# A change to a kernel

A Trainium2 kernel in Tile for eight cores. Each change is traced through the code before it is run; then its result is given, and at the end why.

## The inputs

From the reference program:

~~~python
D_MODEL = 1024
BATCH = 1
SEQ = 128
DEPTH = 1
DEC_BATCH = 1
DEC_SEQ = 512
PAST_LEN = 256
GRID_W = 64
POS_BASE = 10000.0
EPS = 1e-6
HG_HEADS = 4
HG_DK = 128
HG_DV = 128
HG_WIDTH = HG_HEADS * HG_DV
HG_CHUNK = 16
SG_GROUPS = 4
SG_WIDTH = 512
SG_GROUP_DIM = SG_WIDTH // SG_GROUPS
SG_CHUNK = 128
POOL_WINDOWS = (2, 4, 8, 16)
POOL_WIDTH = 512
POOL_GROUP_DIM = POOL_WIDTH // len(POOL_WINDOWS)
N_BRANCH = 3
IN_COLS = 5 * HG_WIDTH + 2 * SG_WIDTH + POOL_WIDTH + N_BRANCH * D_MODEL
D_FF = 2816
CONV_WIDTH = 3
N_MOD = 6
kernel_name = "hybrid_hgrn2_sgmlp_pool_diffusion_step"
_drawn_inputs = setup_float32
def setup_float32(seed: int = 0) -> dict:
    key = jax.random.key(0)
    ks = jax.random.split(key, 32)
    f32 = jnp.float32
    nrm = lambda k, shape, s: jax.random.normal(k, shape, f32) * s
    D = D_MODEL
    return {
        'x_prompt': nrm(ks[0], (BATCH, SEQ, D), 1.0),
        'x_sample': nrm(ks[1], (DEC_BATCH, DEC_SEQ, D), 1.0),
        'c': nrm(ks[2], (DEC_BATCH, D), 1.0),
        'state_hgrn': nrm(ks[3], (DEC_BATCH, DEPTH, 2, HG_HEADS, HG_DK, HG_DV), 0.5),
        'c_ctx': nrm(ks[4], (D,), 1.0),
        'norm_mix': 1.0 + nrm(ks[5], (DEPTH, D), 0.05),
        'norm_ffn': 1.0 + nrm(ks[6], (DEPTH, D), 0.05),
        'w_ada': nrm(ks[7], (DEPTH, D, N_MOD * D), 0.5 * D ** -0.5),
        'b_ada': nrm(ks[8], (DEPTH, N_MOD * D), 0.02),
        'w_in': nrm(ks[9], (DEPTH, D, IN_COLS), D ** -0.5),
        'lb_logits': nrm(ks[10], (DEPTH, 2, HG_WIDTH), 0.5),
        'hg_norm': 1.0 + nrm(ks[11], (DEPTH, HG_DV), 0.05),
        'w_branch_hg': nrm(ks[12], (DEPTH, HG_WIDTH, D), HG_WIDTH ** -0.5),
        'w_branch_sg': nrm(ks[13], (DEPTH, SG_WIDTH, D), SG_WIDTH ** -0.5),
        'w_branch_pool': nrm(ks[14], (DEPTH, POOL_WIDTH, D), POOL_WIDTH ** -0.5),
        'w_out': nrm(ks[15], (DEPTH, D, D), D ** -0.5),
        'sg_norm': 1.0 + nrm(ks[16], (DEPTH, SG_WIDTH), 0.05),
        'sg_w': nrm(ks[17], (DEPTH, SG_GROUPS, SG_CHUNK, SG_CHUNK), SG_CHUNK ** -0.5),
        'sg_b': 1.0 + nrm(ks[18], (DEPTH, SG_GROUPS, SG_CHUNK), 0.1),
        'pool_w': nrm(ks[19], (DEPTH, len(POOL_WINDOWS), POOL_GROUP_DIM, POOL_GROUP_DIM), POOL_GROUP_DIM ** -0.5),
        'pool_scale': 1.0 + nrm(ks[20], (DEPTH, POOL_WIDTH), 0.1),
        'ffn_up': nrm(ks[21], (DEPTH, D, 2 * D_FF), D ** -0.5),
        'ffn_conv_w': nrm(ks[22], (DEPTH, CONV_WIDTH, 2 * D_FF), CONV_WIDTH ** -0.5),
        'ffn_conv_b': nrm(ks[23], (DEPTH, 2 * D_FF), 0.02),
        'ffn_down': nrm(ks[24], (DEPTH, D_FF, D), D_FF ** -0.5),
        'final_norm': 1.0 + nrm(ks[25], (D,), 0.05),
    }
def setup_float32(seed=0):
    import zlib
    import numpy as np
    out = dict(_drawn_inputs(seed))
    spreads = {}
    factors = {'state_hgrn': 25.202,
     'norm_ffn': 4.078,
     'hg_norm': 8.0,
     'sg_norm': 8.0,
     'sg_b': 5.271,
     'pool_scale': 4.014,
     'ffn_conv_b': 8.0}
    for name, (base, spread) in spreads.items():
        noise = np.random.default_rng([zlib.crc32(name.encode()), seed]).standard_normal(out[name].shape)
        drawn = base * np.exp(spread * noise) if base else spread * noise
        out[name] = __import__('jax').numpy.asarray(drawn.astype(out[name].dtype))
    for name, factor in factors.items():
        out[name] = (out[name] * factor).astype(out[name].dtype)
    return out
def setup_inputs():
    return {k: jnp.asarray(v).astype(jnp.bfloat16) for k, v in setup_float32(0).items()}
~~~

## The kernel

This version passes the check below. Parts that the changes do not touch are left out, as marked.

~~~python
import numpy as np
import ml_dtypes
import concourse.bass as bass
from concourse import mybir
F32 = mybir.dt.float32
BF = mybir.dt.bfloat16
U16 = mybir.dt.uint16
AF = mybir.ActivationFunctionType
ALU = mybir.AluOpType
G8 = [list(range(8))]
D = 1024
EPS = 1e-6
NLEV = 7
def input_shard_spec():
    return {}
def _consts():
    bf = ml_dtypes.bfloat16
    t = np.arange(128)
    s_, t_ = np.meshgrid(t, t, indexing="ij")
    T = np.zeros((NLEV + 2, 128, 128), np.float32)
    M = np.zeros((6, 128, 32), np.uint16)
    for lv in range(NLEV):
        B = 128 >> lv
        m = (t_ // B) * B + B // 2 - 1
        right = (t_ % B) >= B // 2
        T[lv] = np.where(right, (s_ > m) & (s_ <= t_), (s_ > t_) & (s_ <= m))
    T[NLEV] = s_ <= t_
    T[NLEV + 1] = s_ > t_
    u, v = np.meshgrid(np.arange(32), np.arange(32), indexing="ij")
    for n, B in enumerate((32, 16, 8, 4, 2)):
        M[n] = np.tile((u // B == v // B) & (u % B < B // 2) & (v % B >= B // 2), (4, 1))
    M[5] = np.tile(u == v, (4, 1))
# ... lines 33 to 41 left out
    for c in range(8):
        d, w = c % 2, (2, 4, 8, 16)[c // 2]
        def full(n):
            a = np.zeros((n, n), np.float32)
            for q in range(n):
                lo, hi = max(q - w // 2, 0), min(q + w // 2, n)
                a[lo:hi, q] = 1.0 / (hi - lo)
                a[q, q] -= 1.0
            return a
# ... lines 51 to 59 left out
        per.append(np.concatenate(cols, axis=1))
    return np.stack(per).astype(np.uint16), pos
def kernel(tc, ins, outs):
# ... lines 63 to 65 left out
    c_pos = nc.inline_tensor(pos)
    c_id = nc.inline_tensor(np.eye(128).astype(ml_dtypes.bfloat16))
    sp = nc.sync.partition_id()
    vp = nc.vector.partition_id()
    V, A, P, T = nc.vector, nc.scalar, nc.gpsimd, nc.tensor
    NT, NM = (NLEV + 2) * 128, 6 * 32
    SET6 = "natural_log_exp_and_others"
    def dep(a, b, sync=False):
        tc.add_manual_dep(a.ins, b.ins.name, mybir.DependencyInfo(
            mybir.DependencyClass.Sync if sync else mybir.DependencyClass.NoSync, mybir.DependencyReason.DATA),
            reason="order")
    last = {}
    def load(out, in_, after=None, eng=None):
        eng = eng or nc.sync
        i = eng.dma_start(out=out, in_=in_)
        if id(eng) in last:
            dep(i, last[id(eng)])
        last[id(eng)] = i
        if after is not None:
            dep(i, after, True)
        return i
    import contextlib
    st = contextlib.ExitStack()
    with st:
        cp = st.enter_context(tc.sbuf_pool(name="const", bufs=1))
        wp = st.enter_context(tc.sbuf_pool(name="wts", bufs=1))
        wk = st.enter_context(tc.sbuf_pool(name="work", bufs=1))
        swb = contextlib.ExitStack()
        wb = swb.enter_context(tc.sbuf_pool(name="wbr", bufs=1))
        sq_st = contextlib.ExitStack()
        p0 = sq_st.enter_context(tc.sbuf_pool(name="p0", bufs=1))
        pre6 = A.preload_act_table_set(SET6)
        xo = p0.tile([80, D], BF, name="xo")
        pos_t = p0.tile([80, D], BF, name="pos_t")
        rowsA = cp.tile([16, 128], BF, name="rowsA")
        idt = cp.tile([128, 128], BF, name="idt")
        load(rowsA[0:8, :], ins["c_ctx"].rearrange("(a b) -> a b", b=128), eng=nc.scalar)
        load(rowsA[8:16, :], ins["c"][0].rearrange("(a b) -> a b", b=128), eng=nc.scalar)
        load(idt[:], c_id[:, :], eng=nc.scalar)
        load(xo[0:64, :], ins["x_sample"][0].rearrange("(j r i) d -> r j i d", j=4, r=8)[
            bass.ds(sp, 1), :, :, :].rearrange("a j i d -> (a j) i d"))
        load(xo[64:80, :], ins["x_prompt"][0][bass.ds(sp * 16, 16), :])
        load(pos_t[:], c_pos[bass.ds(sp, 1), :, :].rearrange("a p f -> p (a f)"))
        wada_v = ins["w_ada"][0].rearrange("(k p) c -> p k c", p=128)
        wadaA = wp.tile([128, 8, 256], BF, name="wadaA")
        load(wadaA[:], wada_v[:, :, bass.ds(sp * 256, 256)])
        badaA = cp.tile([1, 256], BF, name="badaA")
        load(badaA[:], ins["b_ada"][:, bass.ds(sp * 256, 256)])
        rows = cp.tile([64, 128], BF, name="rows")
        RO = {}
        r0 = 0
        for nm, ap, n in (("nmix", ins["norm_mix"][0], 8),
                          ("nffn", ins["norm_ffn"][0], 8), ("fin", ins["final_norm"], 8),
                          ("psc", ins["pool_scale"][0], 4), ("hgn", ins["hg_norm"][0], 1)):
            load(rows[r0:r0 + n, :], ap.rearrange("(a b) -> a b", b=128), eng=nc.scalar)
            RO[nm] = r0
            r0 += n
        NR = r0
        win = ins["w_in"][0].rearrange("(k p) c -> p k c", p=128)
        wf = wp.tile([128, 8, 128], BF, name="wf")
        wq = wp.tile([128, 8, 128], BF, name="wq")
        wi = wp.tile([128, 8, 320], BF, name="wi")
        wg = wp.tile([128, 8, 512], BF, name="wg")
        hs = sp // 2
        ds_ = sp % 2
        load(wf[:], win[:, :, bass.ds(hs * 128 + ds_ * 512 + 512, 128)])
        CA = cp.tile([128, NT + NM + 128 + 768], U16, name="CA")
# ... lines 133 to 138 left out
        ones = cp.tile([128, 128], BF, name="ones")
        V.memset(ones[:], 1.0)
        eps = cp.tile([128, 1], F32, name="eps")
        V.memset(eps[:], EPS)
        def gather(src, dst, pat="R p f -> S p R f"):
            with tc.collective(replica_groups=G8, shared_outs=[dst], sems=1) as cc:
                inc = cc.remote_dma_broadcast_einops(dst, src, remote_sem=cc.sems[0], repeat=pat)
                cc.wait_inc(cc.sems[0], inc, acquire=[dst])
        def a2a(src, dst, pat="R p S f -> S p R f"):
            with tc.collective(replica_groups=G8, shared_outs=[dst], sems=1) as cc:
                inc = cc.remote_dma_broadcast_einops(dst, src, remote_sem=cc.sems[0], rearrange=pat)
                cc.wait_inc(cc.sems[0], inc, acquire=[dst])
        def bc(ap, n):
            return ap.unsqueeze(2).to_broadcast([ap.shape[0], ap.shape[1], n])
        vec = cp.tile([128, 64], F32, name="vec")
        hT_own = None
        xT = wk.tile([128, 8, 80], F32, name="xT")
        hT = wk.tile([128, 8, 640], BF, name="hT", tag="hT")
        cw = cp.tile([128, 6, 4], F32, name="cw")
        wsT = cp.tile([128, 128], BF, name="wsT")
        bcol = cp.tile([128, 1], F32, name="bcol")
        modA = wk.tile([128, 2, 8, 2], F32, name="modA")
        modB = wk.tile([128, 4, 8, 2], F32, name="modB")
        sc = wk.tile([128, 8, 2], BF, name="sc")
        A1 = wk.tile([128, 8, 2], F32, name="A1")
        xf = p0.tile([80, D], F32, name="xf")
        xgs = [p0.tile([128, 8, 4, 80], BF, name=f"xg{h}") for h in range(2)]
        with tc.psum_pool(name="ps0", bufs=1) as ps0:
            pr = ps0.tile([128, 16], BF, name="pr")
            T.transpose(pr[:], rowsA[:], idt[:16, :16])
            vc = wk.tile([128, 16], F32, name="vc")
            ivc = V.tensor_copy(vc[:], pr[:])
            ec = wk.tile([128, 16], F32, name="ec")
            i0 = A.activation(ec[:], vc[:], AF.Exp, scale=-1.0)
            dep(i0, pre6)
            V.tensor_scalar(ec[:], ec[:], float(2.0 ** 60), None, op0=ALU.min)
            A.activation(ec[:], ec[:], AF.Ln, bias=1.0)
            A.activation(ec[:], ec[:], AF.Exp, scale=-1.0)
            V.tensor_tensor(sc[:], vc[:].rearrange("p (s k) -> p k s", s=2),
                            ec[:].rearrange("p (s k) -> p k s", s=2), op=ALU.mult)
            ixf = V.tensor_tensor(xf[:], xo[:], pos_t[:], op=ALU.add)
            dep(ixf, ivc)
            sq = p0.tile([80, D], BF, name="sq")
            ss = wk.tile([80, 1], F32, name="ss")
            i0 = A.activation(sq[:], xf[:], AF.Square, accum_out=ss[:])
            A.activation(ss[:], ss[:], AF.Ln, scale=1.0 / D, bias=eps[:80, :])
            A.activation(ss[:], ss[:], AF.Exp, scale=-0.5)
            xh = p0.tile([80, D], BF, name="xh")
            xhT = wk.tile([128, 8, 80], BF, name="xhT")
            pm = ps0.tile([128, 2, 2], F32, name="pm")
            for m in range(2):
                for k in range(8):
                    T.matmul(pm[:, m, :], lhsT=wadaA[:, k, m * 128:m * 128 + 128], rhs=sc[:, k, :], start=k == 0, stop=False)
                T.matmul(pm[:, m, :], lhsT=badaA[:, m * 128:m * 128 + 128], rhs=ones[0:1, 0:2], start=False, stop=True)
            mod_own = wk.tile([128, 4], F32, name="mod_own")
            V.tensor_copy(mod_own[:], pm[:].rearrange("p m s -> p (m s)"))
            gather(mod_own[:], modA[:].rearrange("p t (r f) s -> p (t r) (f s)", r=4))
            for h in range(2):
                V.tensor_scalar(xh[:, h * 512:h * 512 + 512], xf[:, h * 512:h * 512 + 512], ss[:], None, op0=ALU.mult)
                px = ps0.tile([128, 4, 80], BF, name=f"px{h}")
                for k in range(4):
                    ipx = T.transpose(px[:, k, :], xh[:, (h * 4 + k) * 128:(h * 4 + k + 1) * 128], idt[:80, :80])
                ixh = V.tensor_copy(xhT[:, h * 4:h * 4 + 4, :], px[:])
                gather(xhT[:, h * 4:h * 4 + 4, :].rearrange("p k t -> p (k t)"), xgs[h][:].rearrange("p r k t -> p r (k t)"))
            pv = ps0.tile([128, 64], BF, name="pv")
            i_ = T.transpose(pv[:, :NR], rows[:NR, :], idt[:NR, :NR])
            dep(i_, ipx)
            ivec = V.tensor_copy(vec[:, :NR], pv[:, :NR])
            dep(ivec, ixh)
            V.scalar_tensor_tensor(A1[:], modA[:, 1], 1.0, bc(vec[:, RO["nmix"]:RO["nmix"] + 8], 2), op0=ALU.add, op1=ALU.mult)
            mods_i = []
            for k in range(8):
                xg = xgs[k // 4]
                mod_i = V.tensor_scalar(hT[:, k, 0:512].rearrange("p (j r i) -> p r j i", j=4, r=8),
                                        xg[:, :, k % 4, 0:64].rearrange("p r (j i) -> p r j i", j=4),
                                        A1[:, k, 1:2], modA[:, 0, k, 1:2], op0=ALU.mult, op1=ALU.add)
                mods_i.append(mod_i)
                A.activation(hT[:, k, 512:640].rearrange("p (r i) -> p r i", r=8), xg[:, :, k % 4, 64:80],
                             AF.Identity, scale=A1[:, k, 0:1], bias=modA[:, 0, k, 0:1])
            load(CA[:, 0:NT + NM + 128], c_all[bass.ds(sp, 1), :, 0:NT + NM + 128].rearrange("a p f -> p (a f)"), after=mods_i[1])
            for k_, off in enumerate((2560, 3072, 3584)):
                load(wi[:, :, 128 + 64 * k_:192 + 64 * k_], win[:, :, bass.ds(sp * 64 + off, 64)])
            s0 = cp.tile([128, 128], BF, name="s0")
# ... lines 222 to 227 left out
            wadaB = wp.tile([128, 8, 512], BF, name="wadaB")
            load(wadaB[:], wada_v[:, :, bass.ds(sp * 512 + 2048, 512)])
            badaB = cp.tile([1, 512], BF, name="badaB")
            load(badaB[:], ins["b_ada"][:, bass.ds(sp * 512 + 2048, 512)])
            sgw = cp.tile([128, 128], BF, name="sgw")
            load(sgw[:], ins["sg_w"][0][bass.ds(hs, 1), :, :].rearrange("a t s -> t (a s)"))
            rows2 = cp.tile([1, 128], BF, name="rows2")
            load(rows2[:], ins["sg_b"][0][bass.ds(hs, 1), :])
            vgain = cp.tile([128, 64], BF, name="vgain")
            load(vgain[:], ins["sg_norm"][0][bass.ds(sp * 64, 64)].partition_broadcast(128))
            crows = cp.tile([4, 704], BF, name="crows")
            cwv = ins["ffn_conv_w"][0].rearrange("w (a c) -> w a c", a=2)
            load(crows[0:3, :].rearrange("w (a c) -> w a c", a=2), cwv[:, :, bass.ds(sp * 352, 352)])
            load(crows[3:4, :].rearrange("w (a c) -> w a c", a=2),
                 ins["ffn_conv_b"].rearrange("w (a c) -> w a c", a=2)[:, :, bass.ds(sp * 352, 352)])
            xb = p0.tile([80, D], BF, name="xb")
            P.tensor_copy(xb[:], xf[:])
            px2 = ps0.tile([128, 8, 80], BF, name="px2")
            for k in range(8):
                i_ = T.transpose(px2[:, k, :], xb[:, k * 128:(k + 1) * 128], idt[:80, :80])
                dep(i_, ipx)
            A.activation(xT[:], px2[:], AF.Copy)
        sq_st.close()
        s2 = contextlib.ExitStack()
        p2 = s2.enter_context(tc.sbuf_pool(name="p2", bufs=1, reuse_waits="tile"))
        o_snd = wk.tile([128, 8, 80], BF, name="o_snd")
        o_rcv = wk.tile([128, 8, 80], BF, name="o_rcv")
        sg_snd = wk.tile([64, 8, 80], BF, name="sg_snd")
        sg_rcv = wk.tile([64, 8, 80], BF, name="sg_rcv")
        pz_snd = wk.tile([128, 8, 2, 80], BF, name="pz_snd")
        pz_rcv = wk.tile([128, 8, 2, 80], BF, name="pz_rcv")
        P.memset(pz_snd[64:128, :, 1, :], 0.0)
        g_snd = wk.tile([128, 3, 8, 80], BF, name="g_snd")
        thg = wk.tile([128, 3, 8, 80], BF, name="thg")
        hgate = wk.tile([128, 4, 80], F32, name="hgate")
        merged = wk.tile([128, 8, 80], BF, name="merged")
        A2 = wk.tile([128, 8, 2], F32, name="A2")
        wsg = wb.tile([64, 8, D], BF, name="wsg")
        wpl = wb.tile([64, 8, 128], BF, name="wpl")
        wbp = wb.tile([128, 4, D], BF, name="wbp")
        wbh = wb.tile([128, 4, D], BF, name="wbh")
        wo = wb.tile([128, 8, D], BF, name="wo")
        wu = wp.tile([128, 8, 2, 352], BF, name="wu")
        wd = wp.tile([128, 3, D], BF, name="wd")
        with tc.psum_pool(name="psX", bufs=1) as psX, tc.psum_pool(name="psB", bufs=2) as psB:
            zf = psX.tile([128, 5, 128], F32, name="zf", tag="x")
            zqs = psB.tile([128, 512], F32, name="zqs", tag="f")
            zqp = psB.tile([128, 128], F32, name="zqp", tag="f")
            prev = None
            for h in range(2):
                for k in range(h * 4, h * 4 + 4):
                    for i_ in (T.matmul(zqs[:], lhsT=wq[:, k, :], rhs=hT[:, k, 0:512], start=k == 0, stop=k == 7),
                               T.matmul(zqp[:], lhsT=wq[:, k, :], rhs=hT[:, k, 512:640], start=k == 0, stop=k == 7)):
                        if prev is not None:
                            dep(i_, prev)
                        prev = i_
                for k in range(h * 4, h * 4 + 4):
                    for j in range(5):
# ... lines 286 to 289 left out
            eq = p2.tile([128, 640], F32, name="eq")
# ... lines 291 to 293 left out
            e = p2.tile([128, 5, 128], F32, name="e")
# ... lines 295 to 298 left out
            L = p2.tile([128, 5, 128], F32, name="L")
            A.activation(L[:], e[:], AF.Ln, bias=1.0)
            Lb = p2.tile([128, 5, 128], BF, name="Lb")
            iLb = V.tensor_copy(Lb[:], L[:])
            f = p2.tile([128, 5, 128], F32, name="f")
            A.activation(f[:], L[:], AF.Exp, scale=-1.0)
            ktok = p2.tile([128, 5, 128], BF, name="ktok")
            V.tensor_tensor(ktok[:], e[:], f[:], op=ALU.mult)
            A.activation(eq[:], eq[:], AF.Exp, scale=-1.0)
            PM = p2.tile([128, 2, 640], BF, name="PM")
            q1 = vp % 2
            def slot(e_, lo, hi):
                return PM[:, bass.ds(e_, 1), lo:hi].rearrange("p a t -> p (a t)")
            for src, lo, hi in ((zqs, 0, 512), (zqp, 512, 640)):
                V.scalar_tensor_tensor(slot(1 - q1, lo, hi), src[:], float(128 ** -0.5), eq[:, lo:hi], op0=ALU.mult, op1=ALU.mult)
            pk = psB.tile([128, 5, 128], BF, name="pk", tag="w")
# ... lines 315 to 317 left out
            Eall = p2.tile([128, NLEV + 1, 640], BF, name="Eall")
            Ev = []
            for l0, l1 in ((0, 4), (4, 8)):
                Dp = psB.tile([128, 4, 128], F32, name="Dp", tag="d")
# ... lines 322 to 327 left out
            Wc = p2.tile([128, 5, 32], BF, name="Wc")
            V.memset(Wc[:], 0.0)
            def blocks(dst, g0, g1):
                for j in range(5):
                    for b in range(4):
                        c0 = j * 128 + b * 32
                        T.matmul(dst[b * 32:b * 32 + 32, j, :], lhsT=g0[:, c0:c0 + 32], rhs=g1[:, c0:c0 + 32], start=True, stop=True)
            X = psX.tile([128, 5, 128], F32, name="X", tag="x")
            for lv in range(NLEV):
                B = 128 >> lv
                Dp = psB.tile([128, 4, 128], F32, name="Dp", tag="d")
                for j in range(4):
                    T.matmul(Dp[:, j, :], lhsT=Lb[:, j, :], rhs=Tt[:, lv, :], start=True, stop=True)
                E = Eall[:, lv, :]
# ... lines 342 to 352 left out
                else:
                    W = psB.tile([128, 5, 32], F32, name="W", tag="w")
                    blocks(W, Gt, Gt)
                    V.copy_predicated(Wc[:], Mt[:, lv - 2, :].unsqueeze(1).to_broadcast([128, 5, 32]), W[:])
                if lv == 1:
                    Dp = psB.tile([128, 4, 128], F32, name="Dp", tag="d")
                    for j in range(4):
                        T.matmul(Dp[:, j, :], lhsT=Tt[:, NLEV + 1, :], rhs=Lb[:, j, :], start=True, stop=True)
                    kend = p2.tile([128, 5, 128], BF, name="kend")
                    A.activation(Eall[:, NLEV, 0:512], Dp[:].rearrange("p j t -> p (j t)"), AF.Exp, scale=-1.0)
                    V.tensor_tensor(kend[:].rearrange("p j t -> p (j t)"), Eall[:, NLEV, :], ktok[:].rearrange("p j t -> p (j t)"), op=ALU.mult)
                    pdc = psB.tile([128, 5, 2], F32, name="pdc", tag="w")
                    for j in range(5):
                        T.matmul(pdc[:, j, :], lhsT=Lb[:, j, :], rhs=ones[:, 0:2], start=True, stop=True)
                    dec = p2.tile([128, 10], F32, name="dec")
                    A.activation(dec[:], pdc[:].rearrange("p j s -> p (j s)"), AF.Exp, scale=-1.0)
                if lv == 4:
                    Dp = psB.tile([128, 4, 128], F32, name="Dp", tag="d")
                    for j in range(4):
                        T.matmul(Dp[:, j, :], lhsT=Lb[:, j, :], rhs=Tt[:, NLEV, :], start=True, stop=True)
                    qpre = p2.tile([128, 4, 128], BF, name="qpre")
                    A.activation(qpre[:], Dp[:], AF.Exp, scale=-1.0)
                    V.tensor_tensor(qpre[:].rearrange("p j t -> p (j t)"), qpre[:].rearrange("p j t -> p (j t)"), slot(1 - q1, 0, 512), op=ALU.mult)
                if lv == 2:
                    W = psB.tile([128, 5, 32], F32, name="W", tag="w")
                    blocks(W, PM[:, 0, :], PM[:, 1, :])
                    V.copy_predicated(Wc[:], Mt[:, 5, :].unsqueeze(1).to_broadcast([128, 5, 32]), W[:])
                    Ssb = p2.tile([128, 5, 128], BF, name="Ssb")
# ... lines 381 to 383 left out
            itok = p2.tile([128, 5, 128], BF, name="itok")
            ztok = p2.tile([128, 5, 192], BF, name="ztok")
            for j0, j1 in ((0, 4), (4, 5)):
                zi = psB.tile([128, 4, 128], F32, name="zi", tag="f")
# ... lines 388 to 391 left out
            for j0, j1 in ((0, 2), (2, 4), (4, 5)):
                zi = psB.tile([128, 2, 192], F32, name="zu", tag="f")
# ... lines 394 to 397 left out
            U = psB.tile([128, 4, 128], F32, name="U", tag="d")
            for j in range(4):
                T.matmul(U[:, j, :], lhsT=kend[:, j, :], rhs=itok[:, j, :], start=True, stop=True)
            Up = psB.tile([128, 128], F32, name="Up", tag="w")
            T.matmul(Up[:], lhsT=kend[:, 4, :], rhs=itok[:, 4, :], start=True, stop=True)
            Sall = p2.tile([128, 4, 128], F32, name="Sall")
            tp = [q1 * 3, q1 + 1, 2 - q1, q1 * (-3) + 3]
            def dsl(t, e_):
                return t[:, bass.ds(e_, 1), :].rearrange("p a v -> p (a v)")
            i_ = V.tensor_copy(dsl(Sall, tp[0]), s0[:])
# ... lines 408 to 411 left out
            Sb = p2.tile([128, 4, 128], BF, name="Sb")
            V.tensor_copy(Sb[:], Sall[:])
            oT = psX.tile([128, 5, 128], F32, name="oT", tag="x")
# ... lines 415 to 419 left out
            sfin = wk.tile([128, 128], BF, name="sfin")
            V.tensor_copy(sfin[:], Up[:])
            uv = p2.tile([128, 5, 128], BF, name="uv")
# ... lines 423 to 426 left out
            vsq = p2.tile([128, 5, 64], F32, name="vsq")
            V.tensor_tensor(vsq[:], uv[:, :, 64:128], uv[:, :, 64:128], op=ALU.mult)
            vss = p2.tile([128, 5], F32, name="vss")
            V.tensor_reduce(vss[:], vsq[:], axis=mybir.AxisListType.X, op=ALU.add)
            vssa = p2.tile([128, 8, 5], F32, name="vssa")
            gather(vss[:], vssa[:])
            a2a(o_snd[:], o_rcv[:])
            pws = psB.tile([128, 128], BF, name="pws", tag="w")
            T.transpose(pws[:], sgw[:], idt[:])
            V.tensor_copy(wsT[:], pws[:])
            pb = psB.tile([128, 2], F32, name="pb", tag="w")
            T.matmul(pb[:], lhsT=rows2[:], rhs=ones[0:1, 0:2], start=True, stop=True)
            V.tensor_copy(bcol[:], pb[:, 0:1])
            ppl = psX.tile([64, 5, 128], F32, name="ppl", tag="x")
# ... lines 441 to 449 left out
            def gate_matmul(m):
                zs = psB.tile([128, 512], F32, name="zs", tag="d")
                zp = psB.tile([128, 128], F32, name="zp", tag="f")
                for k in range(8):
                    lw = wg[:, k, m * 128:(m + 1) * 128]
                    T.matmul(zs[:], lhsT=lw, rhs=hT[:, k, 0:512], start=k == 0, stop=k == 7)
                    T.matmul(zp[:], lhsT=lw, rhs=hT[:, k, 512:640], start=k == 0, stop=k == 7)
                tg = p2.tile([128, 640], F32, name="tg", bufs=2)
                i_ = A.activation(tg[:, 0:512], zs[:], AF.Exp, scale=-1.0)
                dep(i_, pre6)
                i_ = A.activation(tg[:, 512:640], zp[:], AF.Exp, scale=-1.0)
                dep(i_, pre6)
                tgs.append(i_)
                V.tensor_scalar(tg[:], tg[:], float(2.0 ** 60), None, op0=ALU.min)
                A.activation(tg[:], tg[:], AF.Ln, bias=1.0)
                return zs, zp, tg
            def spread(t):
                return (t[:, 0:512].rearrange("p (j r i) -> p j r i", j=4, r=8), t[:, 512:640].rearrange("p (r i) -> p r i", r=8))
            tgs = []
            zs, zp, tg = gate_matmul(3)
            A.activation(tg[:], tg[:], AF.Exp, scale=-1.0)
            tv, tpv = spread(tg)
            V.tensor_tensor(pz_snd[:, :, 0, 0:64].rearrange("p r (j i) -> p j r i", j=4), tv,
                            zs[:].rearrange("p (j r i) -> p j r i", j=4, r=8), op=ALU.mult)
            V.tensor_tensor(pz_snd[:, :, 0, 64:80], tpv, zp[:].rearrange("p (r i) -> p r i", r=8), op=ALU.mult)
            a2a(pz_snd[:].rearrange("p r m t -> p r (m t)"), pz_rcv[:].rearrange("p r m t -> p r (m t)"))
            for m in (2, 0, 1):
                zs, zp, tg = gate_matmul(m)
                tv, tpv = spread(tg)
                A.activation(g_snd[:, m, :, 0:64].rearrange("p r (j i) -> p j r i", j=4), tv, AF.Exp, scale=-1.0)
                A.activation(g_snd[:, m, :, 64:80], tpv, AF.Exp, scale=-1.0)
                a2a(g_snd[:, m], thg[:, m])
            vr = p2.tile([128, 5], F32, name="vr")
            V.tensor_reduce(vr[:], vssa[:].rearrange("p r j -> p j r"), axis=mybir.AxisListType.X, op=ALU.add)
            i0 = A.activation(vr[:], vr[:], AF.Ln, scale=1.0 / 512, bias=eps[:])
            dep(i0, pre6)
            A.activation(vr[:], vr[:], AF.Exp, scale=-0.5)
            vn = p2.tile([128, 5, 64], BF, name="vn")
            for j in range(5):
                V.scalar_tensor_tensor(vn[:, j, :], uv[:, j, 64:128], vr[:, j:j + 1], vgain[:], op0=ALU.mult, op1=ALU.mult)
            pmx = psB.tile([128, 320], F32, name="pmx", tag="w")
            T.matmul(pmx[:], lhsT=wsT[:], rhs=vn[:].rearrange("p j c -> p (j c)"), start=True, stop=True)
            osg = p2.tile([128, 5, 64], BF, name="osg")
            V.scalar_tensor_tensor(osg[:], pmx[:].rearrange("p (j c) -> p j c", j=5), bcol[:], uv[:, :, 0:64], op0=ALU.add, op1=ALU.mult)
            psg = psB.tile([64, 5, 128], BF, name="psg", tag="w")
            for j in range(5):
                T.transpose(psg[:, j, :], osg[:, j, :], idt[:])
            V.tensor_copy(sg_snd[:].rearrange("p r (j i) -> p j r i", j=5), psg[:].rearrange("p j (r i) -> p j r i", r=8))
            a2a(sg_snd[:], sg_rcv[:])
            pmB = psB.tile([128, 4, 2], F32, name="pmB", tag="f")
            for m in range(4):
                for k in range(8):
                    T.matmul(pmB[:, m, :], lhsT=wadaB[:, k, m * 128:m * 128 + 128], rhs=sc[:, k, :], start=k == 0, stop=False)
                T.matmul(pmB[:, m, :], lhsT=badaB[:, m * 128:m * 128 + 128], rhs=ones[0:1, 0:2], start=False, stop=True)
            modB_own = wk.tile([128, 8], F32, name="modB_own")
            V.tensor_copy(modB_own[:], pmB[:].rearrange("p m s -> p (m s)"))
            gather(modB_own[:], modB[:].rearrange("p t (r f) s -> p (t r) (f s)", r=2))
            V.scalar_tensor_tensor(A2[:], modB[:, 2], 1.0, bc(vec[:, RO["nffn"]:RO["nffn"] + 8], 2), op0=ALU.add, op1=ALU.mult)
            pc = psB.tile([128, 6, 4], BF, name="pc", tag="f")
            for a in range(2):
# ... lines 510 to 515 left out
            hh = wk.tile([128, 1], F32, name="hh")
# ... lines 517 to 532 left out
        sall = wk.tile([128, 8, 128], BF, name="sall")
        gather(sfin[:], sall[:])
        CH = ((0, 48), (48, 80))
        x1c = [wk.tile([128, 8, hi - lo], F32, name=f"x1{n}") for n, (lo, hi) in enumerate(((0, 49), (48, 80)))]
        h2c = [wk.tile([128, 8, hi - lo], BF, name=f"h2o{n}") for n, (lo, hi) in enumerate(((0, 49), (48, 80)))]
        h2g = [wk.tile([128, 8, 8, hi - lo], BF, name=f"h2g{n}") for n, (lo, hi) in enumerate(((0, 49), (48, 80)))]
        with tc.psum_pool(name="psC", bufs=2) as psC:
            pp1 = psC.tile([128, 4, 80], F32, name="pp1", tag="s")
# ... lines 541 to 543 left out
            pool_o = p3.tile([128, 4, 80], BF, name="pool_o")
            V.tensor_tensor(pool_o[:], pp1[:], bc(vec[:, RO["psc"]:RO["psc"] + 4], 80), op=ALU.mult)
            macc = p3.tile([128, 2, 320], BF, name="macc")
            def branch(gi, kt, lhs, rhs):
                pb_ = psC.tile([128, 2, 512], F32, name="pb_", tag="big", bufs=3)
                for b in range(2):
                    for m in range(4):
                        for k in range(kt):
                            M_ = b * 4 + m
                            T.matmul(pb_[:, b, m * 80:(m + 1) * 80], lhsT=lhs(k, M_), rhs=rhs(k), start=k == 0, stop=k == kt - 1)
                th = thg[:, gi].rearrange("p (b m) t -> p b (m t)", b=2)
                return pb_[:, :, 0:320], th
            pbp, th = branch(2, 4, lambda k, m: wbp[:, k, m * 128:(m + 1) * 128], lambda k: pool_o[:, k, :])
            paces = [V.tensor_tensor(macc[:], th, pbp, op=ALU.mult)]
            osum = p3.tile([128, 4, 80], F32, name="osum")
            ov = o_rcv[:].rearrange("p (h e) t -> p h e t", e=2)
            V.tensor_tensor(osum[:], ov[:, :, 0, :], ov[:, :, 1, :], op=ALU.add)
            osq = p3.tile([128, 320], BF, name="osq")
            A.activation(osq[:], osum[:].rearrange("p h t -> p (h t)"), AF.Square)
            pss = psC.tile([128, 320], F32, name="pss", tag="s")
            T.matmul(pss[:], lhsT=ones[:], rhs=osq[:], start=True, stop=True)
            ors = p3.tile([128, 320], F32, name="ors")
# ... lines 566 to 568 left out
            on = p3.tile([128, 4, 80], BF, name="on")
            V.tensor_tensor(on[:].rearrange("p h t -> p (h t)"), osum[:].rearrange("p h t -> p (h t)"), ors[:], op=ALU.mult)
            pbh, th = branch(0, 4, lambda k, m: wbh[:, k, m * 128:(m + 1) * 128], lambda k: on[:, k, :])
            mt = p3.tile([128, 2, 320], BF, name="mt")
# ... lines 573 to 581 left out
            po = [psC.tile([128, 4, 80], F32, name=f"po{b}", tag="s") for b in range(2)]
# ... lines 583 to 586 left out
            for n, (lo, hi) in enumerate(((0, 49), (48, 80))):
# ... lines 588 to 594 left out
                sq_ = p3.tile([128, 8, w], BF, name=f"sqa{n}")
                A.activation(sq_[:], x1[:], AF.Square)
                p_ = psC.tile([128, w], F32, name=f"pa{n}", tag="s")
                for k in range(8):
                    laststat = T.matmul(p_[:], lhsT=ones[:], rhs=sq_[:, k, :], start=k == 0, stop=k == 7)
                r_ = p3.tile([128, w], F32, name=f"ra{n}")
                A.activation(r_[:], p_[:], AF.Ln, scale=1.0 / D, bias=eps[:])
                lastexp = A.activation(r_[:], r_[:], AF.Exp, scale=-0.5)
                xn = p3.tile([128, 8, w], F32, name=f"xn{n}")
# ... lines 604 to 606 left out
                for l_, h_, s in parts:
                    V.tensor_tensor(h2o[:, :, l_ - lo:h_ - lo], xn[:, :, l_ - lo:h_ - lo], bc(modB[:, 1, :, s], h_ - l_), op=ALU.add)
                gather(h2o[:].rearrange("p k t -> p (k t)"), h2g[n][:].rearrange("p r k t -> p r (k t)"))
        s3.close()
        swb.close()
        lt = st.enter_context(tc.sbuf_pool(name="late", bufs=1, reuse_waits="tile"))
        UW = (386, 259)
        halo = lt.tile([128, 6, 1], F32, name="halo")
        zeros = ((0,), (129, 258))
        acts = [[lt.tile([128, UW[n] - 2], BF, name=f"act{n}{m}") for m in range(3)] for n in range(2)]
        y_snd = [lt.tile([128, 8, 8, hi - lo], BF, name=f"ysnd{n}") for n, (lo, hi) in enumerate(CH)]
        y_rcv = [lt.tile([128, 8, 8, hi - lo], BF, name=f"yrcv{n}") for n, (lo, hi) in enumerate(CH)]
        fos = [lt.tile([hi - lo, D], BF, name=f"fo{n}") for n, (lo, hi) in enumerate(CH)]
        falls = [lt.tile([hi - lo, 8, D], BF, name=f"fall{n}") for n, (lo, hi) in enumerate(CH)]
        with tc.psum_pool(name="psD", bufs=2) as psD, tc.psum_pool(name="psE", bufs=1) as psE:
            def up(n):
                for m in range(3):
                    w = 128 if m < 2 else 96
                    cvs = []
                    for a in range(2):
                        U = psD.tile([128, UW[n]], F32, name="U", tag=f"u{a}")
                        for z in zeros[n]:
                            V.memset(U[:w, z:z + 1], 0.0)
                        if n == 1:
                            V.tensor_copy(U[:w, 0:1], halo[:w, a * 3 + m, :])
                        for k in range(8):
                            lw = wu[:, k, a, m * 128:m * 128 + w]
                            ga, gb = h2g[0][:, :, k, :], h2g[1][:, :, k, :]
                            if n == 0:
                                i_ = T.matmul(U[:w, 1:385].rearrange("p (j r i) -> p j r i", j=3, r=8), lhsT=lw,
                                              rhs=ga[:, :, 0:48].rearrange("p r (j i) -> p j r i", j=3),
                                              start=k == 0, stop=False)
                                T.matmul(U[:w, 385:386], lhsT=lw, rhs=ga[:, 0, 48:49], start=False, stop=k == 7)
                                dep(i_, warm)
                            else:
                                T.matmul(U[:w, 1:259].rearrange("p (e x) -> p e x", e=2)[:, :, 0:128].rearrange(
                                    "p e (r i) -> p e r i", r=8), lhsT=lw,
                                    rhs=gb[:, :, 0:32].rearrange("p r (e i) -> p e r i", e=2), start=k == 0, stop=k == 7)
                        L_ = UW[n] - 2
                        ci = a * 3 + m
                        cv = lt.tile([128, L_], F32, name=f"cv{a}{n}", bufs=2)
                        cb = lt.tile([128, L_], BF if a else F32, name=f"cb{a}{n}", bufs=2)
                        if n == 0:
                            V.tensor_copy(halo[:w, ci, :], U[:w, 384:385])
                        convs.append(A.activation(cv[:w, :], U[:w, 1:L_ + 1], AF.Identity, bias=cw[:w, ci, 3:4], scale=cw[:w, ci, 1:2]))
                        V.scalar_tensor_tensor(cv[:w, :], U[:w, 0:L_], cw[:w, ci, 0:1], cv[:w, :], op0=ALU.mult, op1=ALU.add)
                        V.scalar_tensor_tensor(cb[:w, :], U[:w, 2:L_ + 2], cw[:w, ci, 2:3], cv[:w, :], op0=ALU.mult, op1=ALU.add)
                        cvs.append(cb)
                    sl = lt.tile([128, UW[n] - 2], BF, name=f"sl{n}", bufs=2)
                    silus.append(A.activation(sl[:w, :], cvs[0][:w, :], AF.Silu))
                    dep(silus[-1], pre18)
                    V.tensor_tensor(acts[n][m][:w, :], sl[:w, :], cvs[1][:w, :], op=ALU.mult)
            def down(n):
                ntok = (384, 256)[n]
                for M_ in range(8):
                    y = psD.tile([128, 384], F32, name="y", tag="y" if n == 0 else ("y", "u0", "u1")[M_ % 3], **({"bufs": 3} if n == 0 or M_ % 3 == 0 else {}))
# ... lines 663 to 679 left out
            def final(n):
                lo, hi = CH[n]
                w = hi - lo
                y2 = psE.tile([128, 8, w], F32, name=f"y2{n}", tag="y2")
# ... lines 684 to 686 left out
                x2 = lt.tile([128, 8, w], F32, name=f"x2{n}")
                V.tensor_tensor(x2[:], y2[:], x1c[n][:, :, 0:w], op=ALU.add)
                xb2 = lt.tile([128, 8, w], BF, name=f"xb2{n}")
                V.tensor_tensor(xb2[:], x2[:], bc(vec[:, RO["fin"]:RO["fin"] + 8], w), op=ALU.mult)
                sq_ = lt.tile([128, 8, w], BF, name=f"sqf{n}")
                A.activation(sq_[:], x2[:], AF.Square)
                pf = psE.tile([w, D], BF, name=f"pf{n}", tag="y2")
                for k in range(8):
                    T.transpose(pf[:, k * 128:(k + 1) * 128], xb2[:, k, :], idt[:])
                p_ = psD.tile([w, 1], F32, name=f"pq{n}", tag="y", bufs=3)
                for k in range(8):
                    T.matmul(p_[:], lhsT=sq_[:, k, :], rhs=ones[:, 0:1], start=k == 0, stop=k == 7)
                r3 = lt.tile([w, 1], F32, name=f"r3{n}")
# ... lines 700 to 712 left out
            wtile = psE.tile([128, 512], F32, name="wtile", tag="y2")
# ... lines 714 to 729 left out
~~~

## The check

Each version is built for the chip and then run in the instruction-level simulator with its race detector on. The run must end, and the outputs must be finite and agree with the reference within bounds. A version can fail by a data race, a semaphore race, a deadlock, NaN or inf, wrong values, a read of memory that it has not written, or a refusal by the build. The simulator fills memory that was never written with NaN and refuses most reads of bytes that still belong to an earlier tile. Tile gives a tile its slot at its first write; tiles of one tag take their slots in the order in which the code first writes them, while other ready work may be reordered; a deadlock over slots is found when the kernel is built.

## Change 1, to the kernel above

~~~diff
--- before.py
+++ after.py
@@ -99,13 +99,14 @@
         pos_t = p0.tile([80, D], BF, name="pos_t")
         rowsA = cp.tile([16, 128], BF, name="rowsA")
         idt = cp.tile([128, 128], BF, name="idt")
+        load(xo[0:64, :], ins["x_sample"][0].rearrange("(j r i) d -> r j i d", j=4, r=8)[
+            bass.ds(sp, 1), :, :, :].rearrange("a j i d -> (a j) i d"))
+        apid = nc.scalar.partition_id()
+        load(pos_t[:], c_pos[bass.ds(apid, 1), :, :].rearrange("a p f -> p (a f)"), eng=nc.scalar)
+        load(xo[64:80, :], ins["x_prompt"][0][bass.ds(sp * 16, 16), :])
         load(rowsA[0:8, :], ins["c_ctx"].rearrange("(a b) -> a b", b=128), eng=nc.scalar)
         load(rowsA[8:16, :], ins["c"][0].rearrange("(a b) -> a b", b=128), eng=nc.scalar)
         load(idt[:], c_id[:, :], eng=nc.scalar)
-        load(xo[0:64, :], ins["x_sample"][0].rearrange("(j r i) d -> r j i d", j=4, r=8)[
-            bass.ds(sp, 1), :, :, :].rearrange("a j i d -> (a j) i d"))
-        load(xo[64:80, :], ins["x_prompt"][0][bass.ds(sp * 16, 16), :])
-        load(pos_t[:], c_pos[bass.ds(sp, 1), :, :].rearrange("a p f -> p (a f)"))
         wada_v = ins["w_ada"][0].rearrange("(k p) c -> p k c", p=128)
         wadaA = wp.tile([128, 8, 256], BF, name="wadaA")
         load(wadaA[:], wada_v[:, :, bass.ds(sp * 256, 256)])
@@ -117,7 +118,7 @@
         for nm, ap, n in (("nmix", ins["norm_mix"][0], 8),
                           ("nffn", ins["norm_ffn"][0], 8), ("fin", ins["final_norm"], 8),
                           ("psc", ins["pool_scale"][0], 4), ("hgn", ins["hg_norm"][0], 1)):
-            load(rows[r0:r0 + n, :], ap.rearrange("(a b) -> a b", b=128), eng=nc.scalar)
+            load(rows[r0:r0 + n, :], ap.rearrange("(a b) -> a b", b=128), eng=nc.gpsimd)
             RO[nm] = r0
             r0 += n
         NR = r0
@@ -161,8 +162,10 @@
         modB = wk.tile([128, 4, 8, 2], F32, name="modB")
         sc = wk.tile([128, 8, 2], BF, name="sc")
         A1 = wk.tile([128, 8, 2], F32, name="A1")
-        xf = p0.tile([80, D], F32, name="xf")
-        xgs = [p0.tile([128, 8, 4, 80], BF, name=f"xg{h}") for h in range(2)]
+        xf = p0.tile([80, D], BF, name="xf")
+        xgr = [p0.tile([128, 8, 328 - 8 * h], BF, name=f"xg{h}") for h in range(2)]
+        xgs = [t[:, :, 0:320].rearrange("p r (k t) -> p r k t", k=4) for t in xgr]
+        xhTs = [wk.tile([128, 328 - 8 * h], BF, name=f"xhT{h}") for h in range(2)]
         with tc.psum_pool(name="ps0", bufs=1) as ps0:
             pr = ps0.tile([128, 16], BF, name="pr")
             T.transpose(pr[:], rowsA[:], idt[:16, :16])
@@ -184,27 +187,25 @@
             A.activation(ss[:], ss[:], AF.Ln, scale=1.0 / D, bias=eps[:80, :])
             A.activation(ss[:], ss[:], AF.Exp, scale=-0.5)
             xh = p0.tile([80, D], BF, name="xh")
-            xhT = wk.tile([128, 8, 80], BF, name="xhT")
             pm = ps0.tile([128, 2, 2], F32, name="pm")
             for m in range(2):
                 for k in range(8):
                     T.matmul(pm[:, m, :], lhsT=wadaA[:, k, m * 128:m * 128 + 128], rhs=sc[:, k, :], start=k == 0, stop=False)
                 T.matmul(pm[:, m, :], lhsT=badaA[:, m * 128:m * 128 + 128], rhs=ones[0:1, 0:2], start=False, stop=True)
-            mod_own = wk.tile([128, 4], F32, name="mod_own")
-            V.tensor_copy(mod_own[:], pm[:].rearrange("p m s -> p (m s)"))
-            gather(mod_own[:], modA[:].rearrange("p t (r f) s -> p (t r) (f s)", r=4))
+            V.tensor_copy(xhTs[0][:, 320:328].bitcast(F32), pm[:].rearrange("p m s -> p (m s)"))
             for h in range(2):
                 V.tensor_scalar(xh[:, h * 512:h * 512 + 512], xf[:, h * 512:h * 512 + 512], ss[:], None, op0=ALU.mult)
                 px = ps0.tile([128, 4, 80], BF, name=f"px{h}")
                 for k in range(4):
                     ipx = T.transpose(px[:, k, :], xh[:, (h * 4 + k) * 128:(h * 4 + k + 1) * 128], idt[:80, :80])
-                ixh = V.tensor_copy(xhT[:, h * 4:h * 4 + 4, :], px[:])
-                gather(xhT[:, h * 4:h * 4 + 4, :].rearrange("p k t -> p (k t)"), xgs[h][:].rearrange("p r k t -> p r (k t)"))
+                ixh = V.tensor_copy(xhTs[h][:, 0:320], px[:].rearrange("p k t -> p (k t)"))
+                gather(xhTs[h][:], xgr[h][:])
             pv = ps0.tile([128, 64], BF, name="pv")
             i_ = T.transpose(pv[:, :NR], rows[:NR, :], idt[:NR, :NR])
             dep(i_, ipx)
             ivec = V.tensor_copy(vec[:, :NR], pv[:, :NR])
             dep(ivec, ixh)
+            V.tensor_copy(modA[:].rearrange("p t (r f) s -> p (t r) (f s)", r=4), xgr[0][:, :, 320:328].bitcast(F32))
             V.scalar_tensor_tensor(A1[:], modA[:, 1], 1.0, bc(vec[:, RO["nmix"]:RO["nmix"] + 8], 2), op0=ALU.add, op1=ALU.mult)
             mods_i = []
             for k in range(8):
@@ -240,11 +241,9 @@
             load(crows[0:3, :].rearrange("w (a c) -> w a c", a=2), cwv[:, :, bass.ds(sp * 352, 352)])
             load(crows[3:4, :].rearrange("w (a c) -> w a c", a=2),
                  ins["ffn_conv_b"].rearrange("w (a c) -> w a c", a=2)[:, :, bass.ds(sp * 352, 352)])
-            xb = p0.tile([80, D], BF, name="xb")
-            P.tensor_copy(xb[:], xf[:])
             px2 = ps0.tile([128, 8, 80], BF, name="px2")
             for k in range(8):
-                i_ = T.transpose(px2[:, k, :], xb[:, k * 128:(k + 1) * 128], idt[:80, :80])
+                i_ = T.transpose(px2[:, k, :], xf[:, k * 128:(k + 1) * 128], idt[:80, :80])
                 dep(i_, ipx)
             A.activation(xT[:], px2[:], AF.Copy)
         sq_st.close()
@@ -271,8 +270,8 @@
         wd = wp.tile([128, 3, D], BF, name="wd")
         with tc.psum_pool(name="psX", bufs=1) as psX, tc.psum_pool(name="psB", bufs=2) as psB:
             zf = psX.tile([128, 5, 128], F32, name="zf", tag="x")
-            zqs = psB.tile([128, 512], F32, name="zqs", tag="f")
-            zqp = psB.tile([128, 128], F32, name="zqp", tag="f")
+            zqs = psB.tile([128, 512], F32, name="zqs", tag="w")
+            zqp = psB.tile([128, 128], F32, name="zqp", tag="w")
             prev = None
             for h in range(2):
                 for k in range(h * 4, h * 4 + 4):
@@ -473,29 +472,32 @@
                             zs[:].rearrange("p (j r i) -> p j r i", j=4, r=8), op=ALU.mult)
             V.tensor_tensor(pz_snd[:, :, 0, 64:80], tpv, zp[:].rearrange("p (r i) -> p r i", r=8), op=ALU.mult)
             a2a(pz_snd[:].rearrange("p r m t -> p r (m t)"), pz_rcv[:].rearrange("p r m t -> p r (m t)"))
+            def spatial():
+                vr = p2.tile([128, 5], F32, name="vr")
+                V.tensor_reduce(vr[:], vssa[:].rearrange("p r j -> p j r"), axis=mybir.AxisListType.X, op=ALU.add)
+                i0 = A.activation(vr[:], vr[:], AF.Ln, scale=1.0 / 512, bias=eps[:])
+                dep(i0, pre6)
+                A.activation(vr[:], vr[:], AF.Exp, scale=-0.5)
+                vn = p2.tile([128, 5, 64], BF, name="vn")
+                for j in range(5):
+                    V.scalar_tensor_tensor(vn[:, j, :], uv[:, j, 64:128], vr[:, j:j + 1], vgain[:], op0=ALU.mult, op1=ALU.mult)
+                pmx = psB.tile([128, 320], F32, name="pmx", tag="w")
+                T.matmul(pmx[:], lhsT=wsT[:], rhs=vn[:].rearrange("p j c -> p (j c)"), start=True, stop=True)
+                osg = p2.tile([128, 5, 64], BF, name="osg")
+                V.scalar_tensor_tensor(osg[:], pmx[:].rearrange("p (j c) -> p j c", j=5), bcol[:], uv[:, :, 0:64], op0=ALU.add, op1=ALU.mult)
+                psg = psB.tile([64, 5, 128], BF, name="psg", tag="w")
+                for j in range(5):
+                    T.transpose(psg[:, j, :], osg[:, j, :], idt[:])
+                V.tensor_copy(sg_snd[:].rearrange("p r (j i) -> p j r i", j=5), psg[:].rearrange("p j (r i) -> p j r i", r=8))
+                a2a(sg_snd[:], sg_rcv[:])
             for m in (2, 0, 1):
                 zs, zp, tg = gate_matmul(m)
                 tv, tpv = spread(tg)
                 A.activation(g_snd[:, m, :, 0:64].rearrange("p r (j i) -> p j r i", j=4), tv, AF.Exp, scale=-1.0)
                 A.activation(g_snd[:, m, :, 64:80], tpv, AF.Exp, scale=-1.0)
                 a2a(g_snd[:, m], thg[:, m])
-            vr = p2.tile([128, 5], F32, name="vr")
-            V.tensor_reduce(vr[:], vssa[:].rearrange("p r j -> p j r"), axis=mybir.AxisListType.X, op=ALU.add)
-            i0 = A.activation(vr[:], vr[:], AF.Ln, scale=1.0 / 512, bias=eps[:])
-            dep(i0, pre6)
-            A.activation(vr[:], vr[:], AF.Exp, scale=-0.5)
-            vn = p2.tile([128, 5, 64], BF, name="vn")
-            for j in range(5):
-                V.scalar_tensor_tensor(vn[:, j, :], uv[:, j, 64:128], vr[:, j:j + 1], vgain[:], op0=ALU.mult, op1=ALU.mult)
-            pmx = psB.tile([128, 320], F32, name="pmx", tag="w")
-            T.matmul(pmx[:], lhsT=wsT[:], rhs=vn[:].rearrange("p j c -> p (j c)"), start=True, stop=True)
-            osg = p2.tile([128, 5, 64], BF, name="osg")
-            V.scalar_tensor_tensor(osg[:], pmx[:].rearrange("p (j c) -> p j c", j=5), bcol[:], uv[:, :, 0:64], op0=ALU.add, op1=ALU.mult)
-            psg = psB.tile([64, 5, 128], BF, name="psg", tag="w")
-            for j in range(5):
-                T.transpose(psg[:, j, :], osg[:, j, :], idt[:])
-            V.tensor_copy(sg_snd[:].rearrange("p r (j i) -> p j r i", j=5), psg[:].rearrange("p j (r i) -> p j r i", r=8))
-            a2a(sg_snd[:], sg_rcv[:])
+                if m == 2:
+                    spatial()
             pmB = psB.tile([128, 4, 2], F32, name="pmB", tag="f")
             for m in range(4):
                 for k in range(8):
@@ -611,8 +613,9 @@
         swb.close()
         lt = st.enter_context(tc.sbuf_pool(name="late", bufs=1, reuse_waits="tile"))
         UW = (386, 259)
+        zrow = lt.tile([1, 1], BF, name="zrow")
+        V.memset(zrow[:], 0.0)
         halo = lt.tile([128, 6, 1], F32, name="halo")
-        zeros = ((0,), (129, 258))
         acts = [[lt.tile([128, UW[n] - 2], BF, name=f"act{n}{m}") for m in range(3)] for n in range(2)]
         y_snd = [lt.tile([128, 8, 8, hi - lo], BF, name=f"ysnd{n}") for n, (lo, hi) in enumerate(CH)]
         y_rcv = [lt.tile([128, 8, 8, hi - lo], BF, name=f"yrcv{n}") for n, (lo, hi) in enumerate(CH)]
@@ -625,32 +628,34 @@
                     cvs = []
                     for a in range(2):
                         U = psD.tile([128, UW[n]], F32, name="U", tag=f"u{a}")
-                        for z in zeros[n]:
-                            V.memset(U[:w, z:z + 1], 0.0)
-                        if n == 1:
-                            V.tensor_copy(U[:w, 0:1], halo[:w, a * 3 + m, :])
                         for k in range(8):
                             lw = wu[:, k, a, m * 128:m * 128 + w]
                             ga, gb = h2g[0][:, :, k, :], h2g[1][:, :, k, :]
                             if n == 0:
-                                i_ = T.matmul(U[:w, 1:385].rearrange("p (j r i) -> p j r i", j=3, r=8), lhsT=lw,
+                                i_ = T.matmul(U[:w, 0:384].rearrange("p (j r i) -> p j r i", j=3, r=8), lhsT=lw,
                                               rhs=ga[:, :, 0:48].rearrange("p r (j i) -> p j r i", j=3),
                                               start=k == 0, stop=False)
-                                T.matmul(U[:w, 385:386], lhsT=lw, rhs=ga[:, 0, 48:49], start=False, stop=k == 7)
+                                T.matmul(U[:w, 384:385], lhsT=lw, rhs=ga[:, 0, 48:49], start=False, stop=k == 7)
                                 dep(i_, warm)
                             else:
-                                T.matmul(U[:w, 1:259].rearrange("p (e x) -> p e x", e=2)[:, :, 0:128].rearrange(
+                                T.matmul(U[:w, 0:258].rearrange("p (e x) -> p e x", e=2)[:, :, 0:128].rearrange(
                                     "p e (r i) -> p e r i", r=8), lhsT=lw,
-                                    rhs=gb[:, :, 0:32].rearrange("p r (e i) -> p e r i", e=2), start=k == 0, stop=k == 7)
+                                    rhs=gb[:, :, 0:32].rearrange("p r (e i) -> p e r i", e=2), start=k == 0, stop=False)
+                        if n == 1:
+                            T.matmul(U[:w, 128:129], lhsT=ones[0:1, 0:w], rhs=zrow[:], start=False, stop=True)
                         L_ = UW[n] - 2
                         ci = a * 3 + m
                         cv = lt.tile([128, L_], F32, name=f"cv{a}{n}", bufs=2)
                         cb = lt.tile([128, L_], BF if a else F32, name=f"cb{a}{n}", bufs=2)
                         if n == 0:
-                            V.tensor_copy(halo[:w, ci, :], U[:w, 384:385])
-                        convs.append(A.activation(cv[:w, :], U[:w, 1:L_ + 1], AF.Identity, bias=cw[:w, ci, 3:4], scale=cw[:w, ci, 1:2]))
-                        V.scalar_tensor_tensor(cv[:w, :], U[:w, 0:L_], cw[:w, ci, 0:1], cv[:w, :], op0=ALU.mult, op1=ALU.add)
-                        V.scalar_tensor_tensor(cb[:w, :], U[:w, 2:L_ + 2], cw[:w, ci, 2:3], cv[:w, :], op0=ALU.mult, op1=ALU.add)
+                            V.tensor_copy(halo[:w, ci, :], U[:w, 383:384])
+                        convs.append(A.activation(cv[:w, :], U[:w, 0:L_], AF.Identity, bias=cw[:w, ci, 3:4], scale=cw[:w, ci, 1:2]))
+                        V.scalar_tensor_tensor(cv[:w, 1:L_], U[:w, 0:L_ - 1], cw[:w, ci, 0:1], cv[:w, 1:L_], op0=ALU.mult, op1=ALU.add)
+                        if n == 1:
+                            V.scalar_tensor_tensor(cv[:w, 0:1], halo[:w, ci, :], cw[:w, ci, 0:1], cv[:w, 0:1], op0=ALU.mult, op1=ALU.add)
+                            V.tensor_copy(cb[:w, L_ - 1:L_], cv[:w, L_ - 1:L_])
+                        Lr = L_ - n
+                        V.scalar_tensor_tensor(cb[:w, 0:Lr], U[:w, 1:Lr + 1], cw[:w, ci, 2:3], cv[:w, 0:Lr], op0=ALU.mult, op1=ALU.add)
                         cvs.append(cb)
                     sl = lt.tile([128, UW[n] - 2], BF, name=f"sl{n}", bufs=2)
                     silus.append(A.activation(sl[:w, :], cvs[0][:w, :], AF.Silu))
~~~

### Trace

1. The hunks, in order.
 - Loads: `xo[0:64]` is issued first on sync. `pos_t` moves to the scalar queue with a new `apid`. The `rowsA` and `idt` loads follow it.
 - `rows` loads move to gpsimd.
 - `xf` becomes BF. `xgr` is [128,8,328] and [128,8,320], `xgs` are views of it, and `xhTs` are 328 and 320 wide.
 - `mod_own` and its gather go. Four F32 per partition ride in columns 320:328 of the first half's gather, and `modA` is copied out later.
 - `xb` goes, and `px2` transposes `xf`.
 - `zqs` and `zqp` move from tag "f" to tag "w".
 - The spatial block becomes `spatial()`, called after gate 2.
 - `zrow` is added and `zeros` removed. `U` loses its left pad column, and the convolution's edges are redone.

2. Loads. Does any read lose its writer? `xo` rows 0:64 and 64:80, all of `pos_t`, `rowsA` 0:16 and `idt` are each still written before `T.transpose(pr...)` and `ixf`. `apid` comes from the scalar engine and indexes a DMA issued there, as `sp` does on sync. The transfers are plain with no cast, so either issuing path is legal. The per-engine `last` chain gives forward edges only, and `dep(ixf, ivc)` waits for `rowsA`, which waits for nothing computed. The 29 rows of `rows` are read by the `pv` transpose, a tracked dependency. Closed.

3. `xf` in BF. `xh` takes it with an F32 scalar `ss`, and Square reads it with an F32 accumulator. The rounding is of order 2^-9 before a product already stored in BF. The residual is the same as before, because `xb` was a BF copy of `xf`. `px2` is a BF transpose of a BF operand into BF, as the old one was.

4. The packed gather. Do the shapes and bytes fit? `xhTs[0][:, 320:328].bitcast(F32)` starts at byte 640 and holds 4 words, and `pm` flattened is 2*2 = 4. The start is a multiple of 4, which is the element-alignment rule the Trainium skill gives on its SBUF page. The destination row per sender is 656 bytes, so sender r's words start at 656r+640, also a multiple of 4.
 The view `xgr[0][:, :, 320:328].bitcast(F32)` is [128,8,4]. `modA` as `p (t r) (f s)` with r=4 has 2*4 = 8 by 2*2 = 4. Sender 0 gives t=0, k=0..1; sender 3 gives k=6..7; sender 7 gives t=1, k=6..7. That is the old gather's map.

5. Is every byte of the gather source written? For h=0, columns 0:320 come from `px` (4*80) and 320:328 from `pm`. For h=1 the tile is 320 wide and wholly written. Both writes to `xhTs[0]` precede `gather(xhTs[h][:], xgr[h][:])`. The receive is acquired on the whole `dst`, and the `modA` copy and `xgs` views read that tile. `xgs[h][:, :, k % 4, 0:64]` keeps its shape. The words of an F32 seen as BF may have NaN patterns. The transfer has equal dtypes at both ends, so it is a copy, and no arithmetic reads those columns as BF. Whether a check on the way looks at such bytes is not shown; this remains a small doubt.

6. Vector order. `modA` is written by `V.tensor_copy` after `ivec`, and `A1` and the modulation read it afterwards. The removed gather's wait on `modA` is replaced by the gather of `xgr[0]`, which the copy reads. `ps0` still has `pr`, `pm`, `px0`, `px1`, `pv` and `px2`: six banks.

7. Tags. Can `zqs`/`zqp` in "w" lock? Both "w" slots are taken, and the next "w" tile is `pk`. It needs one of them released. The last printed readers are the two `slot(1 - q1, ...)` operations, which need `eq`, made by ScalarE from the q projection. Nothing on that path needs `pk`: `PM`'s other half is what the key side fills. Sizes: `zqs` is 2048 bytes, one bank, so psB is 3*2 banks and psX 2 banks (2560 bytes), 8 in total. Tag "f" now first serves `zi`, which depends on `hT` and `wi`. The omitted lines around `eq` and `pk` are not guessed at. No cycle appears.

8. `spatial()`. Its inputs `vssa`, `uv`, `wsT`, `bcol` and `vgain` are all written earlier in program order. Its "w" tiles `pmx`, `psg` still follow `pb`, and the gates use only "d" and "f", so each tag's order stands. `a2a(sg_snd...)` now precedes the gate 0 and 1 exchanges on every core alike. `sg_snd` gets 5*16 = 80 columns as before.

9. `U` for n=0. Matmuls write 0:384 and 384:385. L_=384. ScalarE reads 0:384; the left tap reads 0:383 into `cv[1:384]`; with Lr=384 the right tap reads 1:385. Column 385 is never read. Token 0 has no left tap, equal to the old zero. `halo` takes column 383, the last real token, formerly column 384 under the shift.

10. `U` for n=1. `U[:w, 0:258]` as e=2, x=129 gives 0:128 and 129:257, and the `zrow` matmul gives 128. L_=257, so ScalarE reads 0:257, all written. The left tap reads 0:256 into `cv[1:257]`; position 129, the first prompt token, gets column 128 = 0. Position 0 gets `halo`. The right tap with Lr=256 reads 1:257; position 127 gets the zero. Position 256 is copied to `cb`, its right neighbour being the old zero. All taps agree, and columns 257 and 258 are unread.

11. Does column 128 truly become zero? The k=0 matmul has `start=True`, and the Trainium skill's PSUM page says this clears the bits over the whole bank on the quadrants written. The main writes never touch column 128, so its bit stays clear, and the `start=False` matmul overwrites with 1*0. With w=96 it covers the same three quadrants. If it were issued before k=0 it could add to stale data, since `zrow` and `ones` are ready early. Both write one PSUM bank of one tile on TensorE, where pairs keep queue order, and the code writes it after all eight k. The `stop` placement matches n=0, where the last flag also sits on the one-column matmul.

12. Operands: `ones[0:1, 0:w]` by `zrow` is K=1, N=1, both BF from partition 0. Each new Vector operation has at most one PSUM input. `halo` ci is written in `up(0)` and read in `up(1)`, same `ci`. `zrow` adds a small line to the late pool, while p0 shrinks. The omitted `down` consumes `acts`, whose layout is unchanged.

13. Weighing: no fault follows. The riskiest accesses are column 128's late write, closed by `start=k == 0` before it in queue order, and the F32 words inside a BF gather, closed by matching bitcasts at 320:328. The forecast is a pass.

Verdict before the run: it passes the check (chance of passing: 80 in 100).

### Result

The version produced NaN or inf.

~~~text
concourse.bass_interp.WorkerFailure: Worker process crashed during simulation: 7 (exit code 1), 8 (exit code 1)
Worker 7 raised bass_rust.NonfiniteError: xhT0_164 has 3 nan elements, 0.007145579268292682%
(The other workers' errors are in this exception's `raised`, and on stderr.)
~~~

## Trying a fix

Worker 7 reports three NaN elements in `xhT0_164`. The printed percentage is 3 out of 41984, which is 128 × 328: all of `xhTs[0]` counted as BF, the source of `gather(xhTs[h][:], xgr[h][:])`. The change put 512 F32 words from `pm` in columns 320:328. Read as BF, the low half of each word is mantissa bits, and about one pattern in 256 is a NaN, so two or so are expected. Step 5 left this as a doubt; matching dtypes do not settle it. The gather must carry elements that are finite in their own dtype. An F32 word made of two finite BF values takes its exponent from the upper one and is finite. Allocating both packed tiles as F32, with BF views for the activations, keeps the single gather.

~~~diff
--- before.py
+++ after.py
@@ -164,7 +164,7 @@
         A1 = wk.tile([128, 8, 2], F32, name="A1")
         xf = p0.tile([80, D], BF, name="xf")
-        xgr = [p0.tile([128, 8, 328 - 8 * h], BF, name=f"xg{h}") for h in range(2)]
-        xgs = [t[:, :, 0:320].rearrange("p r (k t) -> p r k t", k=4) for t in xgr]
-        xhTs = [wk.tile([128, 328 - 8 * h], BF, name=f"xhT{h}") for h in range(2)]
+        xgr = [p0.tile([128, 8, 164 - 4 * h], F32, name=f"xg{h}") for h in range(2)]
+        xgs = [t[:, :, 0:160].bitcast(BF).rearrange("p r (k t) -> p r k t", k=4) for t in xgr]
+        xhTs = [wk.tile([128, 164 - 4 * h], F32, name=f"xhT{h}") for h in range(2)]
         with tc.psum_pool(name="ps0", bufs=1) as ps0:
             pr = ps0.tile([128, 16], BF, name="pr")
@@ -193,5 +193,5 @@
                     T.matmul(pm[:, m, :], lhsT=wadaA[:, k, m * 128:m * 128 + 128], rhs=sc[:, k, :], start=k == 0, stop=False)
                 T.matmul(pm[:, m, :], lhsT=badaA[:, m * 128:m * 128 + 128], rhs=ones[0:1, 0:2], start=False, stop=True)
-            V.tensor_copy(xhTs[0][:, 320:328].bitcast(F32), pm[:].rearrange("p m s -> p (m s)"))
+            V.tensor_copy(xhTs[0][:, 160:164], pm[:].rearrange("p m s -> p (m s)"))
             for h in range(2):
                 V.tensor_scalar(xh[:, h * 512:h * 512 + 512], xf[:, h * 512:h * 512 + 512], ss[:], None, op0=ALU.mult)
@@ -199,5 +199,5 @@
                 for k in range(4):
                     ipx = T.transpose(px[:, k, :], xh[:, (h * 4 + k) * 128:(h * 4 + k + 1) * 128], idt[:80, :80])
-                ixh = V.tensor_copy(xhTs[h][:, 0:320], px[:].rearrange("p k t -> p (k t)"))
+                ixh = V.tensor_copy(xhTs[h][:, 0:160].bitcast(BF), px[:].rearrange("p k t -> p (k t)"))
                 gather(xhTs[h][:], xgr[h][:])
             pv = ps0.tile([128, 64], BF, name="pv")
@@ -206,5 +206,5 @@
             ivec = V.tensor_copy(vec[:, :NR], pv[:, :NR])
             dep(ivec, ixh)
-            V.tensor_copy(modA[:].rearrange("p t (r f) s -> p (t r) (f s)", r=4), xgr[0][:, :, 320:328].bitcast(F32))
+            V.tensor_copy(modA[:].rearrange("p t (r f) s -> p (t r) (f s)", r=4), xgr[0][:, :, 160:164])
             V.scalar_tensor_tensor(A1[:], modA[:, 1], 1.0, bc(vec[:, RO["nmix"]:RO["nmix"] + 8], 2), op0=ALU.add, op1=ALU.mult)
             mods_i = []
~~~

The gather now moves 164 and 160 finite F32 words per partition, so no low half is inspected as BF. Bytes per row stay at 656 and 640, and both sides keep the same layout, so the pool totals and the received values stand. The new risk is the narrowing `bitcast(BF)` of a sliced F32 tile, above all the three-dimensional `xgs` view. A later fault that this early stop hid is also possible. Chance of passing: 82 in 100.

The patched version passed the check.

The pass confirms that the mod words and activations arrive intact with F32 tiles and BF views; it was not run on a chip. It does not show whether the check goes by the tile's dtype or the access's, since both changed. The same bytes move to the same places as before, so the patch quiets the check by declaring a dtype in which every element is finite. No overlap and no part of the change is given up, and no other printed place needs mending.

## Why change 1 failed

The rule that decides the case is the check's own: no element may be NaN, judged in the dtype under which the data is declared and sent. Before the change `mod_own` was an F32 tile gathered as F32, and that protected these words.

On a chip only the checker's complaint would be absent: sender and receiver are both BF16 in the failing version, the Trainium skill's DMA page makes such an ordinary transfer a copy, and the receiver bitcasts back before any arithmetic.

The trace in hindsight. Step 5 met the cause and let it go. It wrote "Whether a check on the way looks at such bytes is not shown; this remains a small doubt". Its other argument, that no arithmetic reads those columns as BF, answers for a chip and not for a check that fails on NaN. It did not count: the words of eight cores together make some NaN pattern nearly certain. `xhTs` declared `BF`, the `bitcast(F32)` on the write and the gather of `xhTs[h][:]` without a bitcast were all printed.

Step 13 then called these words "closed by matching bitcasts at 320:328". Matching bitcasts settle the value received, not how the bytes look in between. The `modA` map in step 4, the eight banks in step 7 and the columns in steps 9 and 10 hold on recount. The patched version keeps all of them, and no second fault showed.

To carry over. When a change packs F32 words into a BF16 tile through a bitcast and then sends the tile as BF16, count how many low halves can read as NaN under a checker that inspects the elements as BF16.
